# A change to a kernel

A Trainium2 kernel in raw Bass. Each change is traced through the code before it is run; then its result is given, and at the end why.

## The inputs

From the reference program:

~~~python
D_MODEL = 1024
BATCH = 1
SEQ = 512
DEPTH = 1
PLE_DIM = 256
MLA_HEADS = 4
QK_NOPE_DIM = 128
QK_ROPE_DIM = 64
QK_HEAD_DIM = QK_NOPE_DIM + QK_ROPE_DIM
V_HEAD_DIM = 128
Q_LORA_RANK = 256
KV_LORA_RANK = 128
ROPE_THETA = 10000.0
MLA_WIDTH = MLA_HEADS * V_HEAD_DIM
Q_BLOCK = 128
MLSTM_HEADS = 4
MLSTM_HEAD_DIM = 128
MLSTM_WIDTH = MLSTM_HEADS * MLSTM_HEAD_DIM
CONV_WIDTH = 4
CHUNK = 64
D_MIX = MLA_WIDTH + MLSTM_WIDTH
IN_SIZES = (Q_LORA_RANK, KV_LORA_RANK, QK_ROPE_DIM, MLSTM_WIDTH, MLSTM_WIDTH, MLSTM_WIDTH, MLSTM_WIDTH, MLSTM_HEADS, MLSTM_HEADS)
D_IN = sum(IN_SIZES)
D_FF = ((8 * D_MODEL + 3 * 256 - 1) // (3 * 256)) * 256
EPS = 1e-6
DIFF_HEADS = 4
DIFF_HEAD_DIM = 64
DIFF_WIDTH = DIFF_HEADS * 2 * DIFF_HEAD_DIM
FOX_HEADS = 8
FOX_HEAD_DIM = 64
FOX_WIDTH = FOX_HEADS * FOX_HEAD_DIM
MIX_WIDTH = DIFF_WIDTH + FOX_WIDTH
IN_COLS = 3 * DIFF_WIDTH + 3 * FOX_WIDTH + FOX_HEADS
D_FF_2 = 4 * D_MODEL
N_BUCKETS = 32
MAX_DISTANCE = 128
NEG = -1e30
def setup_inputs(seed=0):
    out = dict(first_inputs(seed))
    for name, value in second_inputs(seed + 1).items():
        if name != "x":
            out[name + "_2"] = value
    return out
def setup_inputs(seed=0):
    import zlib
    import numpy as np
    out = dict(_drawn_inputs(seed))
    spreads = {}
    factors = {'q_norm': 4.841,
     'kv_norm': 2.756,
     'conv_b': 14.835,
     'gate_bias_i': 200.0,
     'b_f_2': 48.032,
     'lam_q1_2': 200.0,
     'lam_k1_2': 4.229,
     'lam_q2_2': 120.336,
     'lam_k2_2': 21.592,
     'subln_g_2': 2.743,
     'mlstm_norm': 5.226}
    for name, (base, spread) in spreads.items():
        noise = np.random.default_rng([zlib.crc32(name.encode()), seed]).standard_normal(out[name].shape)
        drawn = base * np.exp(spread * noise) if base else spread * noise
        out[name] = __import__('jax').numpy.asarray(drawn.astype(out[name].dtype))
    for name, factor in factors.items():
        out[name] = (out[name] * factor).astype(out[name].dtype)
    return out
~~~

## The kernel

This version passes the check below. Parts that the changes do not touch are left out, as marked.

~~~python
import math
from contextlib import ExitStack
import numpy as np
import concourse.bass as bass
from concourse import mybir
F32 = mybir.dt.float32
F32R = mybir.dt.float32r
I32 = mybir.dt.int32
ALU = mybir.AluOpType
ACT = mybir.ActivationFunctionType
AXIS_X = mybir.AxisListType.X
P = 128
S = 512
ST = S // P
# ... lines 15 to 30 left out
DF_H, DF_D, FX_H, FX_D = 4, 64, 8, 64
# ... lines 32 to 77 left out
NORM_NO, SQ0, ADD0, RSTD0 = {}, {}, {}, {}
# ... lines 79 to 106 left out
PASSES = {"first": ("ml", "mla"), "df": ("df",), "fx": ("fx",)}
HEADS = {"ml": ML_H, "mla": MLA_H, "df": DF_H, "fx": FX_H}
PER_UNIT = {"ml": (2, 1), "mla": (1, 1), "df": (2, 2), "fx": (1, 1)}
# ... lines 110 to 129 left out
FILLS = {"first": (halves("mo1", 0, 1) | halves("mo2", 2, 3) | halves("mo3", 4, 5) | {step: (key, 0, KD) for step, key in EXPANSIONS.items()}
                   | {ML_STAT: ("mlstat", 0, KD)} | {ML_SPREAD + h: (f"mlnorm{h}", 0, KD) for h in range(ML_H)}
                   | {32: ("out1_0", 4, 6), 33: ("out1_0", 6, 8), 34: ("out1_1", 4, 6), 35: ("out1_1", 6, 8)}),
         "df": (halves("dk1", 0, 1) | halves("dq2", 2, 3) | halves("dk2", 4, 5) | halves("dq3", 6, 7) | halves("dk3", 8, 9)
                | halves("fq0", 10, 11) | halves("fk0", 12, 13) | halves("gates2", 14, 15) | halves("fq1", 16, 17) | halves("fk1", 18, 19)),
         "fx": (halves("fq2", 1, 2) | halves("fk2", 4, 5) | halves("fq3", 7, 8) | halves("fk3", 10, 11)
# ... lines 136 to 145 left out
SCORE0, EXP0, UNIT0, HEAD0 = {}, {}, {}, {}
_s = _e = _u = _h = 0
for _name in ATTN:
    SCORE0[_name], EXP0[_name], UNIT0[_name], HEAD0[_name] = _s, _e, _u, _h
    _s += HEADS[_name] * ST * PER_UNIT[_name][0]
    _e += HEADS[_name] * ST * PER_UNIT[_name][1]
    _u += HEADS[_name] * ST
    _h += HEADS[_name] if _name != "ml" else 0
# ... lines 154 to 159 stand in the diff
PAIR_START, PAIR_COLS = (0, 3 * P), 11 * P
MIX_HI, MIX_LO, SET = 0, 8, 16
QH, QL, KH, KL, VH, VL, ROWS, SEL, BIAS = (SET + n for n in (0, 4, 8, 12, 16, 20, 24, 26, 12))
# ... lines 163 to 168 left out
ARENA = SET + 30
# ... lines 170 to 182 left out
def low_tiles(key):
    h = int(key[2])
    return (df_tiles(h) if key[0] == "d" else FX_TILES[h])["low"]
# ... lines 186 to 192 stand in the diff
    first = 0
    for other in PASSES[a] if a in PASSES else PASSES["first"]:
        if other == a:
            break
        first += HEADS[other]
    h = (step - lag) // ST - first
    return h if step >= lag and (step - lag) % ST == 0 and 0 <= h < HEADS[a] else None
def first_turn(it):
    return isinstance(it, int) and it == 0
def plan_psum(sem):
    uses, freed = {}, {}
    def use(key, bank, full, free, turns=1, step=0):
        uses[key] = (bank, freed.get(bank), full)
        freed[bank] = (free[0], free[1] + (turns - 1) * step)
# ... lines 207 to 214 left out
    def fill(key):
# ... lines 216 to 227 left out
        elif key == "mlstat":
            use(("stat", "ml"), STAT_BANK, (sem.stat_ready, NORM_NO["ml"] + 1), (sem.root_done, NORM_NO["ml"] + 1))
        elif key[:6] == "mlnorm":
            h = int(key[6])
            filled = (sem.spread_ready, NORM_NO["ml"] + 1) if h == ML_H - 1 else (sem.ml_spread, h + 1)
            use(("spread", f"ml{h}"), STAT_BANK, filled, (sem.head_normed, h + 1))
# ... lines 234 to 239 stand in the diff
        for v in range(units_of(g)):
            a, u = unit_at(g, v)
            per, _ = PER_UNIT[a]
            for j in range(per):
                n = SCORE0[a] + per * u + j
                if a == "ml" and j == 1:
                    free = (sem.gated, u + 1)
                else:
                    free = (sem.exp_done, EXP0[a] + PER_UNIT[a][1] * u + j + 1)
                use(("score", a, u, j), SCORE_BANKS[a][(per * u + j) % len(SCORE_BANKS[a])], (sem.score_ready, n + 1), free)
            n = UNIT0[a] + u
# ... lines 251 to 257 stand in the diff
    stat("attn_pre", sem.rstd_copied, 1)
    use("rg", 4, slab("rg"), (sem.rope_read, 1))
    use("lambda", 6, (sem.lambda_ready, 1), (sem.lambda_exp, 1))
    for n, name in enumerate(("cq0", "cq1", "ckv")):
# ... lines 262 to 270 left out
    attention("first")
# ... lines 272 to 302 left out
    use(("stat", "df"), STAT_BANK, (sem.stat_ready, n + 1), (sem.root_done, n + 1))
    for t in range(ST):
        use(f"fv{t}", t + 3, slab("fv", 3), split(f"fv{t}"))
    for h in range(DF_H):
        filled = (sem.spread_ready, n + 1) if h == DF_H - 1 else (sem.df_spread, h + 1)
        use(("spread", f"df{h}"), DF_SPREAD_BANKS[h], filled, (sem.head_normed, ML_H + h + 1))
# ... lines 309 to 332 left out
    use(("last", 0), 4, (sem.part_done, 3), (sem.half_added, KD))
    use(("last", 1), 5, (sem.slab_used, NSLABS), (sem.half_added, KD + 1))
# ... lines 335 to 337 left out
class Semaphores:
    def __init__(self, new):
# ... lines 340 to 349 left out
        self.sq_done = new("sq_done")
# ... lines 351 to 379 left out
        self.exp_done = new("exp_done")
        self.gated = new("gated")
        self.probs_ready = new("probs_ready")
# ... lines 383 to 386 left out
        self.ctx_scaled = new("ctx_scaled")
        self.head_normed = new("head_normed")
        self.mix_hi = new("mix_hi")
        self.mix_lo = new("mix_lo")
# ... lines 391 to 436 left out
        self.group_done = new("group_done")
        self.df_spread = new("df_spread")
        self.df_stat = new("df_stat")
# ... lines 440 to 445 stand in the diff
        def sb(name, shape, dt):
            return ctx.enter_context(nc.sbuf_tensor(name, shape, dt))
        h_sb = sb("residual", [P, KD, S], F32)
# ... lines 449 to 451 left out
        arena = sb("arena", [P, ARENA, S], F32R)
        part = nc.alloc_sbuf_tensor_at("part", [P, KD, S], F32, offset=u_at + -u_at % 32)
        early = nc.alloc_sbuf_tensor_at("early", [P, SET, S], F32, offset=arena_at + -arena_at % 32)
        kept = early[:, MIX_HI + 4:MIX_HI + 4 + DF_H]
        tiles_at = nc.sbuf_base
        tiles = sb("tiles", [P, NTILES, S], F32)
# ... lines 458 to 465 left out
        rowsum = sb("rowsum", [P, NEXP], F32)
        rowinv = negmax
# ... lines 468 to 474 left out
        ident = square[:, 0]
# ... lines 476 to 482 left out
        sem = Semaphores(lambda name: ctx.enter_context(nc.semaphore(name)))
        uses = plan_psum(sem)
        slab_loaded = [ctx.enter_context(nc.semaphore(f"slab_loaded{n}")) for n in range(2)]
        key_twice = [ctx.enter_context(nc.semaphore(f"key_twice{h}")) for h in range(DF_H)]
        fox_query_set = [ctx.enter_context(nc.semaphore(f"fox_query_set{p}")) for p in range(FX_H // 2)]
        fox_key_set = [ctx.enter_context(nc.semaphore(f"fox_key_set{p}")) for p in range(FX_H // 2)]
        fox_rows_set = [ctx.enter_context(nc.semaphore(f"fox_rows_set{h}")) for h in range(FX_H)]
        x_loaded = [ctx.enter_context(nc.semaphore(f"x_loaded{k}")) for k in range(KD)]
        def full(eng, key, it=0, step=0):
            b, _, (filled, value) = uses[key]
            eng.wait_ge(filled, at(value, it, step))
            return bank[b]
# ... lines 495 to 528 left out
        def fx_rows(h):
            return slice((h % 2) * FX_D, (h % 2 + 1) * FX_D), 4 + h // 2
        block = ctx.enter_context(nc.Block())
        @block.sync
        def _(sp):
# ... lines 534 to 547 left out
            def twice(h):
                sp.wait_ge(sem.operand_lo, SPLIT_NO[f"dk{h}"] + 1)
                for j in range(2):
                    own, other = head_rows(j), head_rows(1 - j)
                    for tile in (df_tiles(h)["k"][j], df_tiles(h)["low"][j]):
                        sp.dma_start(arena[other, tile].bitcast(F32), arena[own, tile].bitcast(F32)).then_inc(key_twice[h], 16)
            def fox_query(p):
                sp.wait_ge(sem.operand_hi, SPLIT_NO[f"fq{p}"] + 1)
                for j in range(2):
                    own = head_rows(j)
                    sp.dma_start(arena[own, FX_TILES[p]["one"][j]].bitcast(F32), arena[own, FX_TILES[p]["q"][j]].bitcast(F32)).then_inc(fox_query_set[p], 16)
            def fox_key(p):
                sp.wait_ge(sem.operand_hi, SPLIT_NO[f"fk{p}"] + 1)
                for j in range(2):
                    own, other = head_rows(j), head_rows(1 - j)
                    sp.dma_start(arena[other, FX_TILES[p]["k"][j]].bitcast(F32), arena[own, FX_TILES[p]["k"][j]].bitcast(F32)).then_inc(fox_key_set[p], 16)
            def fox_rows():
                sp.wait_ge(sem.operand_lo, SPLIT_NO["ncum"] + 1)
                for h in range(FX_H):
                    other = head_rows(1 - h % 2)
                    sp.dma_start(arena[other, FX_TILES[h // 2]["low"][h % 2]].bitcast(F32), forget_rows[other, :].bitcast(F32)).then_inc(fox_rows_set[h], 16)
# ... lines 569 to 597 left out
        def _(pool):
# ... lines 599 to 640 left out
        def _(pe):
            def claim(key):
                b, before, _ = uses[key]
                if before:
                    pe.wait_ge(*before)
                return bank[b]
# ... lines 647 to 706 left out
            def stat(name):
                o = claim(("stat", name))
                if name == "cq":
                    pe.wait_ge(sem.sq_done, SQ0[name] + 2)
# ... lines 711 to 718 left out
                if "post" in name or not ADDS[name]:
                    pe.wait_ge(sem.sq_done, SQ0[name] + SQUARES[name])
# ... lines 721 to 726 left out
            def spread(name):
# ... lines 728 to 730 left out
                for i in token_tiles(name):
                    last = pe.matmul(o[:, i * P:(i + 1) * P], rstds[:, RSTD0[name], i:i + 1].to_broadcast([P, P]), ident, start=True, stop=True)
                last.then_inc(sem.spread_ready, 1)
            def projection(key, first=0, end=KD):
                if first == 0:
                    claim(key)
# ... lines 737 to 741 left out
            def fx_fill(key, first, end):
# ... lines 743 to 746 left out
                if m == 0:
                    pe.wait_ge(sem.mix_lo, HEAD0["df"] + DF_H)
                o, slot = claim(key), arrived("out2a", m // 2)
                for k in range(KD // 2):
                    last = three(o[:, :], slab(0, slot, m % 2 * (KD // 2) + k), pair(MIX_HI + k, MIX_LO + k), k == 0, k == KD // 2 - 1)
                last.then_inc(sem.slab_used if m % 2 else sem.part_ready, 1)
            def attention(g, score, values, fill=projection):
                units, unit0 = units_of(g), UNIT0[PASSES[g][0]]
                for step in range(units + LAG_TAIL):
                    v = step - LAG_T
                    if 0 <= v < units:
# ... lines 758 to 764 stand in the diff
                        last.then_inc(sem.pT_ready, 1)
                    if step < units:
                        a, n = unit_at(g, step)
                        score[a](n, n // ST, n % ST)
                    v = step - LAG_PV
                    if 0 <= v < units and v % 2:
                        a, n = unit_at(g, v)
                        h, i = n // ST, n % ST
                        b, before, _ = uses[("ctx", a, h)]
                        if i == 1 and before:
                            pe.wait_ge(*before)
                        pe.wait_ge(sem.pT_lo, unit0 + v + 1)
                        both, alone = bank[b][:, (i - 1) * P:(i + 1) * P], bank[b][:, i * P:(i + 1) * P]
                        for j in (0, i, *range(1, i)):
                            c = PAIR_START[i // 2] + j * 2 * P
                            w = values[a](h, j)
                            if j == i:
                                c += P if i > 1 else 0
                                x = [probsT[:, part, c:c + P] for part in range(2)]
                                three(alone, w, x, False, False)
                            else:
                                x = [probsT[:, part, c:c + 2 * P] for part in range(2)]
                                pe.matmul(both, w[0], x[0], start=j == 0, stop=False)
                            if j == 0:
                                first_w, first_x = w, x
                                continue
                            if j < i:
                                pe.matmul(both, w[0], x[1], start=False, stop=False)
                                pe.matmul(both, w[1], x[0], start=False, stop=False)
                        pe.matmul(both, first_w[0], first_x[1], start=False, stop=False)
                        last = pe.matmul(both, first_w[1], first_x[0], start=False, stop=True)
# ... lines 796 to 801 stand in the diff
            pe.wait_ge(sem.square_loaded, 16)
            spread("attn_pre")
            pe.wait_ge(sem.lambda_product, 1)
            pe.matmul(claim("lambda")[:, 0:2], col("one")[0:DF_D].to_broadcast([DF_D, P]), lam_prod[0:DF_D, :], start=True,
# ... lines 806 to 808 left out
            for n, name in enumerate(CONV):
# ... lines 810 to 816 left out
                elif n == 6:
                    o = claim("gate_cols")
                    pe.wait_ge(sem.gate_scanned, 1)
                    for c in range(2):
                        for i in range(ST):
                            at_ = (c * ST + i) * ML_H
                            last = pe.transpose(o[:, at_:at_ + ML_H], tiles[0:ML_H, TMP + c, i * P:(i + 1) * P], square[0:ML_H, 0, 0:ML_H])
                    last.then_inc(sem.gate_cols_ready, 1)
                    pe.wait_ge(sem.onehot_loaded, 32)
                    pe.matmul(claim("bias")[0:DF_H, :], rel_bias, onehot, start=True, stop=True).then_inc(sem.bias_ready, 1)
# ... lines 827 to 841 left out
            def head_stats(name, squares, done):
                o = claim(("stat", name))
                for h in range(4):
                    pe.wait_ge(sem.sq_done, SQ0[name] + h + 1)
# ... lines 846 to 848 left out
            def head_spread(name, h, done):
                o = claim(("spread", f"{name}{h}"))
                for i in range(ST):
                    factor = rstds[:, RSTD0[name] + h, i:i + 1].to_broadcast([P, P])
# ... lines 853 to 870 left out
            def first_fill(key, first, end):
                if key in EXPANDED:
                    expansion(key)
                elif key == "mlstat":
                    head_stats("ml", lambda h: early[:, ML_SQ[h]], sem.ml_stat)
                elif key[:6] == "mlnorm":
                    if key == "mlnorm0":
                        pe.wait_ge(sem.rstd_done, NORM_NO["ml"] + 1)
                    head_spread("ml", int(key[6]), sem.ml_spread)
# ... lines 880 to 920 left out
            pe.wait_ge(sem.mix_lo, MLA_H)
# ... lines 922 to 998 left out
            def df_score(n, h, i):
# ... lines 1000 to 1006 left out
                for j in range(2):
                    o = claim(("score", "df", n, j))
                    queries = arena[:, df_tiles(h)["q"][j], i * P:w]
                    pe.matmul(o[:, 0:w], queries, arena[:, df_tiles(h)["k"][j], 0:w], start=True, stop=False)
                    pe.matmul(o[:, 0:w], queries, arena[:, df_tiles(h)["low"][j], 0:w], start=False, stop=False)
# ... lines 1012 to 1014 left out
            attention("df", {"df": df_score}, {"df": lambda h, j: pair(VH + j, VL + j, cols_=slice(h * P, (h + 1) * P))})
            def df_stats():
                head_stats("df", lambda h: t(SQ + h % 2), sem.df_stat)
            def df_spreads():
                pe.wait_ge(sem.rstd_done, NORM_NO["df"] + 1)
                for h in range(DF_H):
                    head_spread("df", h, sem.df_spread)
            for n in range(KD // 2):
                slot = arrived("fv", n)
                for k in (2 * n, 2 * n + 1):
                    for i in range(ST):
                        o = claim(f"fv{i}") if k == 0 else bank[uses[f"fv{i}"][0]]
                        x = [part_[:, k, i * P:(i + 1) * P] for part_ in (u_hi, u_lo)]
                        last = three(o[:, :], x, slab(0, slot, (k % 2) * ST, S), k == 0, k == KD - 1)
                last.then_inc(sem.slab_used, 1)
                if n == 0:
# ... lines 1031 to 1036 stand in the diff
                p, j = h // 2, h % 2
                if i == 0:
                    pe.wait_ge(sem.operand_lo, SPLIT_NO[f"fk{p}"] + 1)
                    pe.wait_ge(sem.fox_query, p + 1)
# ... lines 1041 to 1043 left out
                for queries, keys in (("q", "k"), ("one", "low")):
                    pe.matmul(o[:, 0:w], arena[:, FX_TILES[p][queries][j], i * P:w], arena[:, FX_TILES[p][keys][j], 0:w],
                              start=queries == "q", stop=False)
                pe.matmul(o[:, i * P:w], ident_r, mask_r, start=False, stop=True).then_inc(sem.score_ready, 1)
            attention("fx", {"fx": fx_score}, {"fx": lambda h, j: pair(VH + j, VL + j, cols_=slice(h // 2 * P, (h // 2 + 1) * P))}, fx_fill)
            pe.wait_ge(sem.mix_lo, HEAD0["fx"] + FX_H)
            def ob(m, c, part_, between=None):
                s = OUT2B[m // 2]
                pe.wait_ge(sem.slab_lo, s + 1)
                o = claim(("ob", m, c))
                for k in range(KD // 2):
                    last = three(o[:, part_], slab(0, out_slot(OUT2B, m // 2), m % 2 * (KD // 2) + k), pair(MIX_HI + 4 + k, MIX_LO + 4 + k, cols_=part_), k == 0, k == KD // 2 - 1)
# ... lines 1056 to 1074 left out
            for half in range(2):
# ... lines 1076 to 1096 left out
                def down(it, tiles_=range(2), half=half):
                    for i in tiles_:
                        o = None
                        for n in range(2):
                            slot = arrived(f"down_{half}", 2 * i + n, it, 4)
                            if n == 0:
                                key = ("down", half, i)
                                free = sem.half_copied if half == 0 else sem.half_added
                                o = claim(key) if first_turn(it) else bank[uses[key][0]]
                                if not first_turn(it):
                                    pe.wait_ge(free, at(i + 1 - 2, it, 2))
# ... lines 1108 to 1132 left out
        def _(act):
            def slab_hi(s, it=0, step=0):
# ... lines 1135 to 1140 left out
                nc.scalar.activation(w_hi[:, s % 2], raw[:, s % 2], ACT.Copy).then_inc(sem.slab_hi, 1)
            def out_hi(slabs, m):
# ... lines 1143 to 1145 left out
                nc.scalar.activation(w_hi[:, out_slot(slabs, m)], raw[:, s % 2], ACT.Copy).then_inc(sem.slab_hi, 1)
            def aside_hi(s):
                act.wait_ge(slab_loaded[s % 2], (s // 2 + 1) * 16)
                nc.scalar.activation(aside(s, 0), raw[:, s % 2], ACT.Copy).then_inc(sem.slab_hi, 1)
            def operand_hi(name, dst, src, scale=1.0):
                nc.scalar.activation(dst, src, ACT.Copy, scale=scale).then_inc(sem.operand_hi, 1)
# ... lines 1152 to 1200 left out
            def attention(g, softmax, head, filled=None, convert=None):
                units, unit0 = units_of(g), UNIT0[PASSES[g][0]]
                for step in range(units + LAG_TAIL):
                    v = step - LAG_EXP
                    if 0 <= v < units:
                        a, n = unit_at(g, v)
                        if a == "mla" and n < 4:
                            act.wait_ge(sem.gated, ML_H * ST - (n == 0))
                            act.wait_ge(sem.pT_ready, unit0 + ML_H * ST - (n < 3))
                        elif a != "ml" and n >= 4:
                            act.wait_ge(sem.pT_ready, unit0 + v - 4 + 1)
                        for j in range(PER_UNIT[a][1]):
                            softmax[a](n, n // ST, n % ST, j)
                    v = step - LAG_T
                    if 0 <= v < units:
                        a, n = unit_at(g, v)
                        w = (v % ST + 1) * P
                        o = full(act, ("pT", a, n))
                        if unit0 + v >= 4:
                            act.wait_ge(sem.ctx_ready, (unit0 + v) // 2 - 1)
                        nc.scalar.activation(transposed(0, v % ST), by_key_tile(o, w), ACT.Copy).then_inc(sem.pT_hi, 1)
                    if fill_ended(g, step - 1) and filled:
                        filled(fill_ended(g, step - 1))
                    key = fill_begun(g, step)
                    if convert:
                        convert(step)
                    elif key and key[:2] == "oa":
                        if int(key[2]) % 2 == 0:
                            slab_hi(SLAB0["out2a"] + int(key[2]) // 2)
                    elif key:
                        slab_hi(SLAB0[key])
                    head(step)
            def softmax_exp(a):
                def run(n, h, i, j):
                    e = EXP0[a] + PER_UNIT[a][1] * n + j
                    w = (i + 1) * P
                    act.wait_ge(sem.negmax_done, e - ML_H * ST + 1)
                    o = bank[uses[("score", a, n, j)][0]]
                    nc.scalar.activation(tiles[:, PROB + exp_slot(a, n, j), 0:w], o[:, 0:w], ACT.Exp, bias=negmax[:, e:e + 1],
                                         accum_out=rowsum[:, e:e + 1]).then_inc(sem.exp_done, 1)
                return run
# ... lines 1242 to 1330 left out
                nc.scalar.activation(tiles[:, PROB + exp_slot("ml", n, 0), 0:w], o[:, 0:w], ACT.Exp,
                                     bias=neg_m[:, i * ML_H + h:i * ML_H + h + 1]).then_inc(sem.exp_done, 1)
            def plain_head(a, rows):
                def run(step):
                    h = at_head(a, step, LAG_HEAD)
                    if h is not None:
                        r, tile = rows(h)
                        nc.scalar.activation(arena[r, MIX_HI + tile], full(act, ("ctx", a, h))[r, :], ACT.Copy).then_inc(sem.mix_hi, 1)
                return run
# ... lines 1340 to 1359 left out
            def copy_and_square(name, norm, slabs, it):
                for i in range(2):
# ... lines 1362 to 1368 left out
                    nc.scalar.activation(tiles[:, m], o[:, :], ACT.Copy).then_inc(sem.out_copied, 1)
            nc.scalar.activation(root_table[:, :], col("one"), ACT.Sqrt)
            def out1(m, c, part_):
# ... lines 1372 to 1374 left out
                nc.scalar.activation(tiles[:, SQ + m % 2, part_], o[:, part_], ACT.Square).then_inc(sem.sq_done, 1)
                nc.scalar.activation(tiles[:, m, part_], o[:, part_], ACT.Copy).then_inc(sem.out_copied, 1)
# ... lines 1377 to 1398 left out
            def glu(it):
                for i in range(4):
# ... lines 1401 to 1405 left out
                    if i % 2 == 0:
                        act.wait_ge(sem.gate_scaled, at(m + 1, it, 2))
                        nc.scalar.activation(t(TMP + m), t(TMP + m), ACT.Silu).then_inc(sem.silu_done, 1)
                    else:
                        act.wait_ge(sem.hidden_scaled, at(m + 1, it, 2))
                        nc.scalar.activation(arena[:, at(m, it, 2)], t(SQ + m), ACT.Copy).then_inc(sem.hidden_hi, 1)
# ... lines 1412 to 1426 left out
            def keep_projection(k):
                if k == 1:
                    slab_hi(SLAB0["proj"] + 1)
                for n in range(k + 1 if k else 0, min(k + 2, KD)):
                    act.wait_ge(sem.y_scaled, Y0["ffn_post"] + n + 1)
                    nc.scalar.activation(t(n), full(act, f"proj{n}")[:, :], ACT.Copy).then_inc(sem.proj_done, 1)
            pre_hi(2, lambda k: act.wait_ge(sem.h_done, H0["ffn_post"] + k + 1), SLAB0["ple"], also=keep_projection)
            def next_hi(k):
                act.wait_ge(sem.h_done, H0["ple"] + k + 1)
                nc.scalar.activation(u_hi[:, k], h_sb[:, k], ACT.Copy, scale=col("ln_attn_pre_2", k)).then_inc(sem.u_hi, 1)
                nc.scalar.activation(t(k), h_sb[:, k], ACT.Square).then_inc(sem.sq_done, 1)
            for m in range(KD):
# ... lines 1439 to 1443 left out
                nc.scalar.activation(t(TMP + m % 2), o[:, :], ACT.Sigmoid).then_inc(sem.ple_sigmoid, 1)
# ... lines 1445 to 1478 left out
            nc.scalar.activation(l_row, e_row, ACT.Ln, bias=cols[0:FX_H, COLS["one"]:COLS["one"] + 1]).then_inc(sem.forget_log, 1)
            for h in range(DF_H):
                act.wait_ge(sem.ctx_scaled, h + 1)
                if h >= 2:
                    act.wait_ge(sem.df_stat, h - 1)
                nc.scalar.activation(t(SQ + h % 2), kept[:, h], ACT.Square).then_inc(sem.sq_done, 1)
            slab_hi(SLAB0["fv"] + 1)
            n = NORM_NO["df"]
            o = full(act, ("stat", "df"))
            all_roots = roots[:, RSTD0["df"]:RSTD0["df"] + DF_H].rearrange("p h n -> p (h n)")
            nc.scalar.activation(all_roots, o[:, 0:DF_H * ST], ACT.Sqrt, scale=1.0 / P, bias=col("eps_down")).then_inc(sem.root_done, 1)
            act.wait_ge(sem.forget_cum, 1)
            nc.scalar.activation(forget_rows[0:FX_H, :], tiles[0:FX_H, PROB + 3], ACT.Copy)
            operand_hi("ncum", forget_rows[HALF:HALF + FX_H, :], tiles[0:FX_H, PROB + 3])
            slab_hi(SLAB0["fv"] + 2)
            for h in range(DF_H):
                act.wait_ge(sem.head_normed, ML_H + h + 1)
                nc.scalar.activation(ar(MIX_HI + h), t(TMP + h % 2), ACT.Copy).then_inc(sem.mix_hi, 1)
            slab_hi(SLAB0["fv"] + 3)
            tokens_hi("fv", VH, "pre_2")
            def fx_filled(key):
                if key[:2] != "oa":
                    projected_hi(key)
# ... lines 1502 to 1508 stand in the diff
                if m >= 2:
                    act.wait_ge(sem.ssum_done, ADD0["post_2"] + m)
                nc.scalar.activation(tiles[:, SQ + m % 2, part_], tiles[:, m, part_], ACT.Square).then_inc(sem.sq_done, 1)
            def late_ob(m):
                act.wait_ge(sem.out_summed, m + 1 + KD // 2)
                act.wait_ge(sem.ssum_done, ADD0["post_2_b"] + max(m - 5, 0))
                nc.scalar.activation(tiles[:, SQ + m % 2, LATE], tiles[:, m, LATE], ACT.Square).then_inc(sem.sq_done, 1)
# ... lines 1516 to 1546 left out
            for half in range(2):
                first = KF1 + half * HALF2
                def up(it, half=half, first=first):
                    for i in range(2):
# ... lines 1551 to 1555 left out
                        nc.scalar.activation(arena[:, at(i, it, 2)], t(SQ + i), ACT.Copy).then_inc(sem.hidden_hi, 1)
# ... lines 1557 to 1561 left out
                def down(it, tiles_=range(2), half=half):
                    for i in tiles_:
# ... lines 1564 to 1566 left out
                        if half == 0:
                            o = full(act, ("down", 0, i), it, 4)
                            nc.scalar.activation(tiles[:, m], o[:, :], ACT.Copy).then_inc(sem.half_copied, 1)
                        else:
# ... lines 1571 to 1573 left out
                            nc.scalar.activation(t(SQ + i), tiles[:, m], ACT.Square).then_inc(sem.sq_done, 1)
# ... lines 1575 to 1580 left out
            for c, (name, part_) in enumerate((("mlp_post_2", EARLY), ("mlp_post_2_b", LATE))):
                act.wait_ge(sem.half_added, KD + c)
                act.wait_ge(sem.ssum_done, ADD0["mlp_post_2"] + KD - 1)
                nc.scalar.activation(tiles[:, SQ + 1, part_], tiles[:, KD - 1, part_], ACT.Square).then_inc(sem.sq_done, 1)
                root(name, D)
        @block.vector
        def _(dve):
# ... lines 1588 to 1592 left out
            def tt(o, a, b, op):
                return nc.vector.tensor_tensor(o, a, b, op)
# ... lines 1595 to 1627 left out
            def add_square(name, k, it=0, step=0, before=0):
                dve.wait_ge(sem.sq_done, at(SQ0[name] + k + 1, it, step))
                if before or not isinstance(it, int):
                    dve.wait_ge(sem.ssum_done, at(ADD0[name] + before, it, step))
                tt(t(SSUM), t(SSUM), t(SQ + k % 2), ALU.add).then_inc(sem.ssum_done, 1)
            def add_part(name, n, m, part_):
                dve.wait_ge(sem.sq_done, SQ0[name] + n + 1)
                dve.wait_ge(sem.ssum_done, ADD0[name] + n + (not name.endswith("_b")))
                tt(tiles[:, SSUM, part_], tiles[:, SSUM, part_], tiles[:, SQ + m % 2, part_], ALU.add).then_inc(sem.ssum_done, 1)
            def add_all(name):
                for k in range(1, KD):
                    dve.wait_ge(sem.sq_done, SQ0[name] + k + 1)
# ... lines 1640 to 1673 left out
            def post_norm(name, gain, then):
                factor = rstd(name)
# ... lines 1676 to 1696 left out
            def post_norm_by_parts(name, gain, r, pre_gain, between):
                for c, part_ in enumerate(PARTS):
                    own = name + "_b" * c
                    factor = rstd(own)
# ... lines 1701 to 1727 left out
            def attention(g, normalise, maxima, head, taken, split=None, convert=None):
                units, unit0 = units_of(g), UNIT0[PASSES[g][0]]
                for step in range(units + LAG_TAIL):
                    v = step - LAG_LO
                    if 0 <= v < units:
                        a, n = unit_at(g, v)
                        w = (v % ST + 1) * P
                        dve.wait_ge(sem.pT_hi, unit0 + v + 1)
                        low(transposed(1, v % ST), by_key_tile(bank[uses[("pT", a, n)][0]], w),
                            transposed(0, v % ST)).then_inc(sem.pT_lo, 1)
                    v = step - LAG_NORM
                    if 0 <= v < units:
                        a, n = unit_at(g, v)
                        normalise[a](n)
                    key = fill_ended(g, step - 1)
                    if key and taken:
                        taken(key)
                    if step < units:
                        a, n = unit_at(g, step)
                        if a in maxima:
                            maxima[a](n)
                    if key and split:
                        split(key)
                    key = fill_begun(g, step)
                    if convert:
                        convert(step)
                    elif key and key[:2] == "oa":
                        if int(key[2]) % 2 == 0:
                            slab_lo(SLAB0["out2a"] + int(key[2]) // 2)
                    elif key:
                        slab_lo(SLAB0[key])
                    head(step)
            def row_maxima(a):
                per = PER_UNIT[a][1]
                def run(step):
                    w = (step % ST + 1) * P
                    for j in range(per):
                        e = EXP0[a] + per * step + j
                        o = full(dve, ("score", a, step, j))
                        nc.vector.tensor_reduce(negmax[:, e:e + 1], o[:, 0:w], AXIS_X, ALU.max,
                                                negate=True).then_inc(sem.negmax_done, 1)
                return run
            def softmax(a, normalise):
                per = PER_UNIT[a][1]
                def run(v):
                    e = EXP0[a] + per * v
                    dve.wait_ge(sem.exp_done, e + per)
                    link(nc.vector.reciprocal(rowinv[:, e:e + per], rowsum[:, e:e + per]))
                    normalise(v, e, (v % ST + 1) * P).then_inc(sem.probs_ready, 1)
                return run
            def one_softmax(a):
                def run(v, e, w):
                    p = tiles[:, PROB + exp_slot(a, v, 0), 0:w]
                    return nc.vector.tensor_scalar(p, p, rowinv[:, e:e + 1], None, ALU.mult)
                return run
# ... lines 1783 to 1869 left out
            def ranks_scaled():
                factor = rstd("cq")
                for n in range(2):
                    stt(early[:, RANK_RAW[n]], early[:, RANK_RAW[n]], col("q_norm", n), factor[:, :], ALU.mult, ALU.mult).then_inc(sem.rank_scaled, 1)
                factor = rstd("ckv")
# ... lines 1875 to 1939 left out
                    dve.wait_ge(sem.pT_ready, UNIT0["ml"] + v - 1)
                p = tiles[:, PROB + prob_slot("ml", v), 0:w]
                stt(p, o[:, 0:w], 1.0, tiles[:, PROB + exp_slot("ml", v, 0), 0:w], ALU.mult, ALU.mult,
                    accum_out=rowsum[:, e:e + 1]).then_inc(sem.gated, 1)
# ... lines 1944 to 1949 left out
            def mix_low(a, h, r, tile, src):
                dve.wait_ge(sem.mix_hi, HEAD0[a] + h + 1)
                low(arena[r, MIX_LO + tile], src, arena[r, MIX_HI + tile]).then_inc(sem.mix_lo, 1)
            def ml_normed(h):
                if h >= 2:
                    dve.wait_ge(sem.ml_lo, h - 1)
                factor = full(dve, ("spread", f"ml{h}"))
# ... lines 1957 to 1963 left out
            def plain_head(a, rows_of):
                def run(step):
                    h = at_head(a, step, LAG_HEAD)
                    if h is not None:
                        r, tile = rows_of(h)
                        mix_low(a, h, r, tile, bank[uses[("ctx", a, h)][0]][r, :])
                return run
# ... lines 1971 to 2018 left out
            def glu(it):
                for i in range(4):
# ... lines 2021 to 2029 left out
                    if i % 2 == 0:
                        if not first_turn(it):
                            dve.wait_ge(sem.hidden_lo, at(m - 1, it, 2))
                        tt(t(TMP + m), o[:, :], t(RSTD), ALU.mult).then_inc(sem.gate_scaled, 1)
                    else:
                        tt(t(SQ + m), o[:, :], t(RSTD), ALU.mult).then_inc(sem.up_scaled, 1)
                        dve.wait_ge(sem.up_scaled, at(m + 1, it, 2))
                        dve.wait_ge(sem.silu_done, at(m + 1, it, 2))
                        tt(t(SQ + m), t(SQ + m), t(TMP + m), ALU.mult).then_inc(sem.hidden_scaled, 1)
# ... lines 2039 to 2062 left out
            def ple(m):
# ... lines 2064 to 2067 left out
                tt(gate, gate, t(m), ALU.mult).then_inc(sem.ple_scaled, 1)
                dve.wait_ge(sem.ple_scaled, m + 1)
                tt(h_sb[:, m], h_sb[:, m], gate, ALU.add).then_inc(sem.h_done, 1)
# ... lines 2071 to 2080 left out
            def projected(key):
# ... lines 2082 to 2085 left out
                tt(t(TMP), o[:, :], t(RSTD), ALU.mult).then_inc(sem.projected, 1)
# ... lines 2087 to 2105 left out
                p0, p1 = (tiles[:, PROB + exp_slot("df", v, j), 0:w] for j in range(2))
# ... lines 2107 to 2109 left out
            def df_head(step):
                h = at_head("df", step, LAG_HEAD)
                if h is not None:
                    o = full(dve, ("ctx", "df", h))
                    link(nc.vector.tensor_scalar(kept[:, h], o[:, :], DOWN, CLAMP, ALU.mult, ALU.min))
                    nc.vector.tensor_scalar(kept[:, h], kept[:, h], -CLAMP, None, ALU.max).then_inc(sem.ctx_scaled, 1)
            rows = slice(0, FX_H)
            raw_f = tiles[rows, TMP + 1]
            def df_taken(key):
# ... lines 2119 to 2121 left out
                tt(raw_f, full(dve, key)[rows, :], tiles[rows, RSTD], ALU.mult).then_inc(sem.forget_in, 1)
# ... lines 2123 to 2126 left out
            dve.wait_ge(sem.ctx_ready, UNIT0["fx"] // 2)
# ... lines 2128 to 2131 left out
            nc.vector.tensor_copy(forget_rows[:, :], col("zero").to_broadcast([P, S]))
# ... lines 2133 to 2139 left out
            inverse_root("df")
            dve.wait_ge(sem.operand_hi, SPLIT_NO["ncum"] + 1)
            low(forget_rows[GATE_F_ROW:GATE_F_ROW + FX_H, :], f, forget_rows[rows, :])
            low(forget_rows[HALF + GATE_F_ROW:HALF + GATE_F_ROW + FX_H, :], f, forget_rows[rows, :]).then_inc(sem.operand_lo, 1)
            slab_lo(SLAB0["fv"] + 2)
            def df_normed(h):
                factor = full(dve, ("spread", f"df{h}"))
                stt(t(TMP + h % 2), kept[:, h], sub_gain[:, 0:1], factor[:, :], ALU.mult, ALU.mult).then_inc(sem.head_normed, 1)
            df_normed(0)
            df_normed(1)
            for h in range(DF_H):
                mix_low("df", h, slice(0, P), h, t(TMP + h % 2))
                if h + 2 < DF_H:
                    dve.wait_ge(sem.mix_lo, HEAD0["df"] + h + 1)
# ... lines 2154 to 2166 stand in the diff
                if m == 0:
                    dve.wait_ge(sem.part_kept, KD)
                tt(tiles[:, m, part_], o[:, part_], part[:, m, part_], ALU.add).then_inc(sem.out_summed, 1)
            every = slice(0, S)
# ... lines 2171 to 2212 left out
            for half in range(2):
                first = KF1 + half * HALF2
                def up(it, half=half, first=first):
                    for i in range(2):
# ... lines 2217 to 2228 left out
                        stt(t(TMP + i), o[:, :], 0.0, t(RSTD), ALU.max, ALU.mult).then_inc(sem.relu_done, 1)
# ... lines 2230 to 2232 left out
                        tt(t(SQ + i), t(TMP + i), t(TMP + i), ALU.mult).then_inc(sem.hidden_scaled, 1)
# ... lines 2234 to 2239 left out
                def down(it, tiles_=range(2), half=half):
                    for i in tiles_:
                        for n in range(2):
                            slab_lo(SLAB0[f"down_{half}"] + 2 * i + n, it, 4)
                        if half == 1:
                            o = full(dve, ("down", 1, i), it, 4)
                            m = at(i, it, 2)
                            tt(tiles[:, m], tiles[:, m], o[:, :], ALU.add).then_inc(sem.half_added, 1)
# ... lines 2248 to 2254 left out
            def last_sum(c, part_):
                o = full(dve, ("last", c))
                tt(tiles[:, KD - 1, part_], tiles[:, KD - 1, part_], o[:, part_], ALU.add).then_inc(sem.half_added, 1)
# ... lines 2258 to 2260 left out
            for c, (name, part_) in enumerate((("mlp_post_2", EARLY), ("mlp_post_2_b", LATE))):
                factor = rstd(name)
                for k in range(KD):
                    if c == 0 and k == 3:
                        last_sum(1, LATE)
                    stt(tiles[:, k, part_], tiles[:, k, part_], col("ln_mlp_post_2", k), factor[:, part_], ALU.mult, ALU.mult).then_inc(sem.y_scaled, 1)
                    if k not in BY_POOL:
                        dve.wait_ge(sem.y_scaled, Y0[name] + k + 1)
                        tt(h_sb[:, k, part_], h_sb[:, k, part_], tiles[:, k, part_], ALU.add).then_inc(sem.h_done, 1)
# ... lines 2270 to 2387 left out
~~~

## The check

Each version is built for the chip and then run in the instruction-level simulator with its race detector on. The run must end, and the outputs must be finite and agree with the reference within bounds. A version can fail by a data race, a semaphore race, a deadlock, NaN or inf, wrong values, a read of memory that it has not written, or a refusal by the build. The simulator fills memory that was never written with NaN and refuses most reads of bytes that still belong to an earlier tile.

## Change 1, to the kernel above

~~~diff
--- before.py
+++ after.py
@@ -154,6 +154,7 @@
 NEXP = _e
 LAG_EXP, LAG_NORM, LAG_T, LAG_LO, LAG_PV = 1, 2, 3, 4, 5
 LAG_HEAD = LAG_PV + ST
+LAG_FACTOR = LAG_HEAD - 3
 LAG_TAIL = LAG_PV + 1
 DF_SPREAD_BANKS = (0, 1, 2, 7)
 CONVERT_BEFORE = {1: 7, 2: 8, 4: 9, 6: 10, 8: 11, 10: 12}
@@ -186,7 +187,7 @@
 PROB, MO, TMP, SSUM, SQ, RSTD, NTILES = 0, 4, 8, 10, 11, 13, 14
 PT_BANKS, STAT_BANK = (3, 4), 7
 SCORE_BANKS = {"ml": (0, 1, 2, 6), "mla": (0, 1, 2), "df": (0, 1, 2, 6), "fx": (0, 1, 2)}
-CTX_BANKS = {"ml": (5,), "mla": (5, 6), "df": (5,), "fx": (5, 6)}
+CTX_BANKS = {"ml": (5,), "mla": (5, 6), "df": (5,), "fx": (5,)}
 def at(n, it, per):
     return it * per + n
 def at_head(a, step, lag):
@@ -234,6 +235,9 @@
         else:
             use(key, STAT_BANK, slab(key), (sem.projected, PROJECTED.index(key) + 1))
     def attention(g):
+        if g == "fx":
+            for h in range(FX_H):
+                use(("factor", h), 6, (sem.fox_factor, h + 1), (sem.fox_kept, h + 1))
         for step in range(units_of(g) + LAG_TAIL):
             if fill_begun(g, step):
                 fill(fill_begun(g, step))
@@ -251,7 +255,7 @@
             use(("pT", a, u), PT_BANKS[n % 2], (sem.pT_ready, n + 1), (sem.pT_lo, n + 1))
             if u % ST == ST - 1:
                 n = HEAD0[a] + u // ST
-                free = {"ml": (sem.sq_done, SQ0["ml"] + u // ST + 1), "df": (sem.ctx_scaled, u // ST + 1)}
+                free = {"ml": (sem.sq_done, SQ0["ml"] + u // ST + 1), "df": (sem.ctx_scaled, u // ST + 1), "fx": (sem.fox_scaled, u // ST + 1)}
                 use(("ctx", a, u // ST), CTX_BANKS[a][u // ST % len(CTX_BANKS[a])], (sem.ctx_ready, (UNIT0[a] + u + 1) // 2), free.get(a, (sem.mix_lo, n + 1)))
     for t in range(ST):
         use(f"mv{t}", t, slab("mv", 3), split(f"mv{t}"))
@@ -440,6 +444,10 @@
         self.sel_set = new("sel_set")
         self.bias_near = new("bias_near")
         self.fox_query = new("fox_query")
+        self.fox_inverse = new("fox_inverse")
+        self.fox_factor = new("fox_factor")
+        self.fox_kept = new("fox_kept")
+        self.fox_scaled = new("fox_scaled")
 def build(nc, xT, pT_in, pos_in, cols_in, square_in, onehot_in, relb_in, stream, out):
     scratch = nc.dram_tensor("bias_rows", [DF_H, S], F32, kind="Internal").ap()
     with ExitStack() as ctx:
@@ -758,7 +766,10 @@
                         a, n = unit_at(g, v)
                         i = v % ST
                         o = claim(("pT", a, n))
-                        pe.wait_ge(sem.probs_ready, unit0 + v + 1)
+                        if a == "fx":
+                            pe.wait_ge(sem.exp_done, EXP0["fx"] + v + 1)
+                        else:
+                            pe.wait_ge(sem.probs_ready, unit0 + v + 1)
                         src = PROB + prob_slot(a, n)
                         for j in range(i + 1):
                             last = pe.transpose(o[:, j * P:(j + 1) * P], tiles[:, src, j * P:(j + 1) * P], ident)
@@ -796,6 +807,8 @@
                         last.then_inc(sem.ctx_ready, 1)
                     if step in FILLS[g]:
                         fill(*FILLS[g][step])
+                    if g == "fx" and at_head("fx", step, LAG_FACTOR) is not None:
+                        fox_factor(at_head("fx", step, LAG_FACTOR))
             tokens("mv", "mv", fresh=0, norm="attn_pre")
             every = [u(k) for k in range(KD)]
             features("rg", arrived("rg"), 0, every).then_inc(sem.slab_used, 1)
@@ -1031,6 +1044,12 @@
                     df_stats()
                 elif n == 1:
                     df_spreads()
+            def fox_factor(h):
+                o, e = claim(("factor", h)), EXP0["fx"] + h * ST
+                pe.wait_ge(sem.fox_inverse, h + 1)
+                for i in range(ST):
+                    last = pe.matmul(o[:, i * P:(i + 1) * P], rowinv[:, e + i:e + i + 1].to_broadcast([P, P]), ident, start=True, stop=True)
+                last.then_inc(sem.fox_factor, 1)
             def fx_score(n, h, i):
                 w = (i + 1) * P
                 o = claim(("score", "fx", n, 0))
@@ -1502,7 +1521,19 @@
                     return
                 m = int(key[2])
                 nc.scalar.activation(part[:, m], full(act, key)[:, :], ACT.Copy).then_inc(sem.part_kept, 1)
-            attention("fx", {"fx": softmax_exp("fx")}, plain_head("fx", fx_rows), fx_filled)
+            def fox_head(step):
+                h = at_head("fx", step, LAG_FACTOR + 1)
+                if h is not None:
+                    r, tile = fx_rows(h)
+                    if h:
+                        act.wait_ge(sem.mix_lo, HEAD0["fx"] + h)
+                    nc.scalar.activation(tiles[r, TMP + 1], full(act, ("factor", h))[r, :], ACT.Copy).then_inc(sem.fox_kept, 1)
+                h = at_head("fx", step, LAG_HEAD)
+                if h is not None:
+                    r, tile = fx_rows(h)
+                    act.wait_ge(sem.fox_scaled, h + 1)
+                    nc.scalar.activation(arena[r, MIX_HI + tile], tiles[r, TMP + 1], ACT.Copy).then_inc(sem.mix_hi, 1)
+            attention("fx", {"fx": softmax_exp("fx")}, fox_head, fx_filled)
             nc.scalar.activation(root_table[:, :], col("one"), ACT.Sqrt)
             def ob(m, c, part_):
                 act.wait_ge(sem.out_summed, m + 1 + c * KD // 2)
@@ -2154,13 +2185,30 @@
                     df_normed(h + 2)
             slab_lo(SLAB0["fv"] + 3)
             tokens_lo("fv", VH, VL, "pre_2")
+            def fox_inverse(v):
+                if v % ST == ST - 1:
+                    e = EXP0["fx"] + v + 1 - ST
+                    dve.wait_ge(sem.exp_done, e + ST)
+                    nc.vector.reciprocal(rowinv[:, e:e + ST], rowsum[:, e:e + ST]).then_inc(sem.fox_inverse, 1)
+            def fox_head(step):
+                h = at_head("fx", step, LAG_HEAD)
+                if h is not None:
+                    r, _ = fx_rows(h)
+                    o = full(dve, ("ctx", "fx", h))
+                    dve.wait_ge(sem.fox_kept, h + 1)
+                    tt(tiles[r, TMP + 1], o[r, :], tiles[r, TMP + 1], ALU.mult).then_inc(sem.fox_scaled, 1)
+                if h != FX_H - 1:
+                    h = at_head("fx", step, LAG_HEAD + 1)
+                if h is not None:
+                    r, tile = fx_rows(h)
+                    mix_low("fx", h, r, tile, tiles[r, TMP + 1])
             def fx_taken(key):
                 if key[:2] != "oa":
                     projected(key)
             def fx_split(key):
                 if key[:2] != "oa":
                     projected_lo(key)
-            attention("fx", {"fx": softmax("fx", one_softmax("fx"))}, {"fx": row_maxima("fx")}, plain_head("fx", fx_rows), fx_taken, fx_split)
+            attention("fx", {"fx": fox_inverse}, {"fx": row_maxima("fx")}, fox_head, fx_taken, fx_split)
             clear_sum("post_2")
             def ob(m, c, part_):
                 o = full(dve, ("ob", m, c))
~~~

### Trace

**Step 1: the hunks in order.**
- `LAG_FACTOR = LAG_HEAD - 3`, so 9 − 3 = 6.
- `CTX_BANKS["fx"]` goes from banks 5, 6 to bank 5 alone.
- `plan_psum.attention("fx")` plans eight `("factor", h)` uses on bank 6: full by `fox_factor`, freed by `fox_kept`.
- The fx ctx uses are now freed by `(fox_scaled, h + 1)` instead of `mix_lo`.
- PE: fx transposes wait on `exp_done` instead of `probs_ready`; `fox_factor(h)` is called at the end of a step and defined before `fx_score`.
- ACT: `fox_head` replaces `plain_head`, writing `tiles[r, TMP + 1]` (tile 9) and then MIX_HI.
- DVE: `fox_inverse` replaces the in-place softmax scaling; `fox_head` scales ctx into tile 9 and calls `mix_low`.

**Step 2: head timetable.** fx has 8·4 = 32 units and `range(38)` gives steps 0..37. For head h the last score is at step 4h+3, the last exp at 4h+4, and `fox_inverse` at 4h+5. The factor matmuls come at 4h+6, the factor copy at 4h+7, PV of v=4h+1 at 4h+6, PV of v=4h+3 at 4h+8, and scaling at 4h+9.
- h=0: 5, 6, 7, 8, 9. h=7: 33, 34, 35, 36, 37.
- Does the tail lose head 7's low part, since LAG_HEAD + 1 would need step 38? At step 37 h is 7, so `if h != FX_H - 1` is false and `mix_low` runs with h=7 there. Head 6 ran it at step 34. At step 9 h is 0 and is replaced by None; at step 10 it becomes 0. All eight heads are covered once, in order.

**Step 3: is the algebra the same?** The factor matmul gives out[m, q] = sum over k of rowinv[k]·ident[k, q] = rowinv[q], on every row m and per query tile i. ctx has features on partitions and queries on columns (`both = bank[b][:, (i - 1) * P:(i + 1) * P]`, moving operand `probsT`). Scaling after PV by 1/rowsum[q] therefore equals scaling the probabilities. Exponentials are at most 1 after the row maximum is subtracted, so sums stay small, and the maximum's own exponential, which is 1, keeps rowsum positive. The operand form is that of `spread`: a broadcast column against `ident`. Four `start=True` groups write disjoint columns and none accumulates later, so bits cleared over the bank, as the Trainium skill's PSUM page describes, harm nothing.

**Step 4: `rowinv = negmax`.** Could the reciprocal overwrite a bias still needed by an exp? It writes columns e..e+3 with e = EXP0 + v − 3, after `dve.wait_ge(sem.exp_done, e + ST)`, which is EXP0 + v + 1: all four exps of the head, rowsums included. Columns are unique per unit. PE reads them after `pe.wait_ge(sem.fox_inverse, h + 1)`.

**Step 5: transposes without `probs_ready`.** Unit v's exp writes PROB + `exp_slot`, and PE reads `prob_slot`. The old code scaled `exp_slot` in place and transposed `prob_slot`, so for fx they name one tile. The wait EXP0 + v + 1 counts unit v. Reuse from n=4 still waits `pT_ready` at unit0+v−3. The removed DVE write takes its only local use of `probs_ready` with it; its count is not needed by any later printed wait. Values and keys keep their own order: `fx_score` waits `operand_lo`, and PV waits `pT_lo`.

**Step 6: bank 6.** The prior fx-time owner is `fv3` (t + 3 = 6), whose split is the first factor's `before`. Factor h then waits `fox_kept` ≥ h, posted by ACT after its only read. Fills seen in the plan use STAT_BANK; the lines choosing the `oa` bank are left out. A later claimant of bank 6 gets `(fox_kept, 8)`. No second engine reads it.

**Step 7: bank 5.** ctx h+1 first writes at PE step 4h+10, after `fox_scaled` ≥ h+1. That increment sits on the `tt` that reads `o[r, :]`. ACT no longer reads ctx, so DVE's read is the last. A later owner waits `fox_scaled` 8.

**Step 8: is there a wait cycle?**
- PE 4h+10 needs DVE 4h+9's head.
- That needs ctx from PE 4h+8, `fox_kept` from ACT 4h+7, and, earlier in the same DVE step, the score from PE 4h+9, `pT_hi` from ACT 4h+8 and `exp_done` from ACT 4h+8.
- PE 4h+9 needs `exp_done` up to unit 4h+6 (ACT 4h+7) and `pT_lo` of 4h+4 (DVE 4h+8).
- ACT 4h+9 waits `fox_scaled` h+1 from DVE 4h+9. DVE's conversion waits in that step look to ACT's `filled` and `slab_hi`, which ACT issues before `head(step)`.
- ACT 4h+11 waits `ctx_ready` (4h+8)//2 − 1 = 2h+3, from PE 4h+10, later than DVE 4h+9.
- ACT 4h+7 waits `mix_lo` of head h−1, from DVE 4h+6, which waits `mix_hi` from ACT 4h+5; its factor comes from PE 4h+6, needing `fox_inverse` from DVE 4h+5.
- At step 37: DVE scales, ACT copies, DVE takes the low part.

Every edge goes to an earlier step, or to an earlier position in the same one.

**Step 9: tile 9.** Who still reads it when ACT writes it for h=0 without a `mix_lo` wait? `df_normed(3)` wrote it; ACT copied it in its own queue, and DVE's `mix_low("df", 3, ...)` read it. ACT reaches the write only after `fox_factor` 1, which follows `fox_inverse` 1 from DVE, issued after that `mix_low`, and the Trainium skill calls VectorE's queue strict FIFO with a pipe flush between ops. `tokens_lo` and several unit waits lie between as well.
- For h ≥ 1 the line `act.wait_ge(sem.mix_lo, HEAD0["fx"] + h)` closes reuse, though neighbouring heads use different halves anyway.
- DVE's in-place `tt` waits `fox_kept`; ACT's copy waits `fox_scaled`; `mix_low` waits `mix_hi`, which follows `fox_scaled`, closing DVE's own read-after-write.
- The fx projections print only `t(TMP)`, tile 8. Lines around 2082 are partly left out and show no other use.

**Step 10: legality.** `tt` has one PSUM and one SBUF input at the same row range. ACT copies PSUM to SBUF. The matmul output is four 512-byte pieces, 2048 bytes, one bank. MIX_HI tile 4 + h//2 aliases `kept`, but ACT waited all the df `head_normed` counts before fx. No SBUF is added. Four semaphores are small against the 256 on the core, of which some are reserved; the full list is left out.

**Step 11: weighing.** No fault stands on the printed lines. The riskiest access is ACT's first write to tile 9; `full(act, ("factor", h))` closes it through `fox_inverse`. The single ctx bank is closed by the `fox_scaled` entry in the plan. The forecast is a pass, with residual doubt on unprinted uses of tile 9 and bank 6.

Verdict before the run: it passes the check (chance of passing: 83 in 100).

### Result

The version passed the check.

## Why change 1 passed

A near version deadlocked:

~~~text
DeadlockException: Deadlock detected!
simulate(): machine quiescent with 19 timeline(s) still parked — deadlock:
  core 0 I-10061: parked on SemWait { wait: SyncWait { sync_type: semaphore, id: 194, ant_name: Some("rest_ready"), wait_mode: sem_ge_imm, wait_value: Some(1), wait_reg: None }, receive_overhead_ns: 11 }
  core 0 I-10670: parked on SemWait { wait: SyncWait { sync_type: semaphore, id: 101, ant_name: Some("slab_lo"), wait_mode: sem_ge_reg, wait_value: None, wait_reg: Some("SP_tmp_204") }, receive_overhead_ns: 0 }
[cut]
~~~

From that version to this one:

~~~diff
--- before.py
+++ after.py
@@ -2198,5 +2198,6 @@
                     dve.wait_ge(sem.fox_kept, h + 1)
                     tt(tiles[r, TMP + 1], o[r, :], tiles[r, TMP + 1], ALU.mult).then_inc(sem.fox_scaled, 1)
-                h = at_head("fx", step, LAG_HEAD + 1)
+                if h != FX_H - 1:
+                    h = at_head("fx", step, LAG_HEAD + 1)
                 if h is not None:
                     r, tile = fx_rows(h)
~~~

The easiest place to break is the last head's low part. The fx pass has 32 units and `LAG_TAIL` is 6, so `range(units + LAG_TAIL)` gives steps 0 to 37. `mix_low` for head h normally runs at step 4h + 10: 10 for head 0, 34 for head 6, and 38 for head 7, which never comes.

`if h != FX_H - 1:` keeps h = 7 at step 37, right after that head is scaled, so `mix_low` issues there. At steps without a scaled head h is None, and the later lag is tried as usual. Each head is therefore taken once.

Without that line, step 37 tests 37 − 10 = 27, not a multiple of `ST`, and h becomes None. `mix_lo` then stops at `HEAD0["fx"] + 7`, while PE asks for `pe.wait_ge(sem.mix_lo, HEAD0["fx"] + FX_H)`, one more than that. PE halts before the `ob` products.

The message shows waits on `rest_ready` and `slab_lo`, likely downstream of that halt; the shown part names no `mix_lo` wait. The rule comes from the code: every increment a later wait counts, beyond those issued before the loop, must fall inside the loop's range or be issued after the loop.

On a chip. No chip run of this version is shown, and a pass in the simulator leaves that open.

The trace in hindsight. The forecast was right. Step 2 decided it: it asked whether head 7's low part is lost, found that step 38 does not exist, and closed it with the kept h = 7 at step 37. The near version's deadlock confirms that this was a real risk.

The lags, step 8's step numbers and step 9's tile number recount correctly.

Step 8 on `slab_hi` and conversion waits, step 6 on the `oa` bank and step 9 on other users of tile 9 rest partly on left-out lines. The pass settles these doubts for the simulator only. Step 11 named the first tile 9 write as riskiest; the run pair shows trouble at the loop's tail instead, which step 2 had already closed.

To carry over. When a change delays one stage of a pipelined loop by a step, compute that stage's step for the last head against the loop's range, and compare the total of its semaphore increments with the wait that follows the loop.
